# A change to a kernel

A Trainium2 kernel in raw Bass. Each change is traced through the code before it is run; then its result is given, and at the end why.

## The inputs

From the reference program:

~~~python
D_MODEL = 1024
BATCH = 1
SEQ = 256
DEPTH = 2
CTX_LEN = 256
GRID_W = 64
HEAD_DIM = 64
ROPE_THETA = 10000.0
QBLK = 128
EPS = 1e-6
A_HEADS = (D_MODEL // 2) // HEAD_DIM
A_KV_HEADS = A_HEADS // 4
A_WIDTH = A_HEADS * HEAD_DIM
B_WIDTH = D_MODEL - A_WIDTH
CONV_WIDTH = 31
AB_IN = A_WIDTH + 2 * A_KV_HEADS * HEAD_DIM + 2 * B_WIDTH
C_HEADS = (D_MODEL // 2) // HEAD_DIM
C_KV_HEADS = C_HEADS // 4
C_WIDTH = C_HEADS * HEAD_DIM
WINDOW = 128
D_WIDTH = D_MODEL - C_WIDTH
POOL_SIZES = (2, 4, 8, 16)
POOL_GROUP_WIDTH = D_WIDTH // len(POOL_SIZES)
CD_IN = C_WIDTH + 2 * C_KV_HEADS * HEAD_DIM + D_WIDTH
N_EXPERT_GROUPS = 4
EXPERTS_PER_GROUP = 8
N_EXPERTS = N_EXPERT_GROUPS * EXPERTS_PER_GROUP
TOP_K_INNER = 2
D_EXPERT = D_MODEL // 2
MOE_BLOCK = 128
NSA_HEADS = 8
NSA_KV_GROUPS = 1
NSA_HPG = NSA_HEADS // NSA_KV_GROUPS
SB_HEADS = 4
SB_HEAD_DIM = 128
ROPE_THETA_2 = 500000.0
ROT_DIM = HEAD_DIM // 4
CMP_BLOCK = 32
CMP_STRIDE = 16
CMP_HIDDEN = 256
SEL_BLOCK = 64
def setup_inputs(seed=0):
    out = dict(first_inputs(seed))
    for name, value in second_inputs(seed + 1).items():
        if name != "x":
            out[name + "_2"] = value
    return out
def setup_inputs(seed=0):
    import zlib
    import numpy as np
    out = dict(_drawn_inputs(seed))
    spreads = {}
    factors = {'ln1_g': 5.877,
     'q_norm_a': 8.0,
     'k_norm_a': 8.0,
     'conv_b': 13.86,
     'conv_ln_g': 18.039,
     'conv_ln_b': 18.31,
     'q_norm_c': 28.703,
     'k_norm_c': 26.235,
     'sink_c': 8.0,
     'pool_scale': 20.15,
     'rt_grp_b': 33.964,
     'rt_exp_b': 25.531,
     'ln2_g': 4.93,
     'norm_g_2': 2.929,
     'cmp_pe_2': 4.852}
    for name, (base, spread) in spreads.items():
        noise = np.random.default_rng([zlib.crc32(name.encode()), seed]).standard_normal(out[name].shape)
        drawn = base * np.exp(spread * noise) if base else spread * noise
        out[name] = jnp.asarray(drawn.astype(out[name].dtype))
    for name, factor in factors.items():
        out[name] = (out[name] * factor).astype(out[name].dtype)
    return out
~~~

## The kernel

This version passes the check below. Parts that the changes do not touch are left out, as marked.

~~~python
from contextlib import ExitStack
import concourse.bass as bass
from concourse import mybir
F32 = mybir.dt.float32
I32 = mybir.dt.int32
U32 = mybir.dt.uint32
ALU = mybir.AluOpType
ACT = mybir.ActivationFunctionType
AX_X = mybir.AxisListType.X
P = 128
D = 1024
KC = D // P
NX = 256
TG = 2
QT = NX // P
EPS = 1e-6
NEG = -1e30
HEADS = 8
DH = 64
SC_A = DH ** -0.5
QC = HEADS * DH // P
QKC = QC + 1
TAPS = 31
HALO = TAPS // 2
BC = 4
POOLS = (2, 4, 8, 16)
PPAD = 8
NG, NE, DE = 4, 32, 512
EC = DE // P
RL = NG + NE
SLOTS = 64
PAIR = 2 * SLOTS
MAXB = 48
CB, CS = 32, 16
NCMP = (NX - CB) // CS + 1
CPAD = 32
SBH, SBD = 4, 128
SC_B = SBD ** -0.5
FF = 4 * D
IN_W = 512 + 6 * 64 + 24 + 3 * 512 + 2 * D
COL_SB = 512 + 6 * 64 + 24
COL_MG = COL_SB + 3 * 512
TWO_PI = 6.283185307179586
C1 = 6.28125
C2 = 0.0019350051879882812
C3 = TWO_PI - C1 - C2
LINKS2 = 93
MAGIC = 12582912.0
PARAMS = [("cond", 2 * KC), ("mod_b", 2 * 48), ("ln1_g", 2 * KC), ("ln2_g", 2 * KC), ("qn_a", 1), ("kn_a", 1),
          ("conv_w", BC * TAPS), ("conv_b", BC), ("cln_g", BC), ("cln_b", BC), ("qn_c", 1), ("kn_c", 1),
          ("sink", HEADS), ("pool_scale", BC), ("rt_w", 2 * KC * RL), ("rt_b", 2 * RL)]
CONSTS = [("ident", P), ("headones", P), ("rot_a", P), ("swap", P), ("rot_b", P), ("dup0", P), ("dup1", P),
          ("tri_strict", P), ("negtri", P), ("trineg", P), ("band1", P), ("m01", P), ("iota", P),
          ("cos", NX), ("sin", NX), ("maskc", QT * NCMP), ("visc", QT * NCMP), ("invf", 1), ("eps", 1), ("fold", 16)]
LPARAMS = [("norm_g", 4 * KC), ("pe", 2 * (CB // 2)), ("w2", 2 * 2 * 64)]
def offsets(layout):
    out, at = {}, 0
    for name, n in layout:
        out[name] = (at, n)
        at += n
    return out, at
RING = 6
SLAB = 4096
def hybrid_program(nc, xT_in, params_in, consts_in, invcnt_in, lparams_in, pos_in, mod_w, w_in_ab, w_out_ab, w_in_cd,
                   w_out_cd, pool_w, ex_gate, ex_up, ex_down, w_in_2, cmp_w1, w_nsa_o, w_sb_o, w_out_2, w_ff1, w_ff2,
                   outT, y_rows):
    po, n_par = offsets(PARAMS)
    co, n_con = offsets(CONSTS)
    lo, n_lp = offsets(LPARAMS)
    ctx = ExitStack()
    with ctx:
        def sb(name, shape, dt=F32):
            return ctx.enter_context(nc.sbuf_tensor(name, shape, dt))
        def sem(name):
            return ctx.enter_context(nc.semaphore(name))
        ring = sb("ring", [P, RING, SLAB])
        xT = sb("xT", [P, TG, KC, NX])
        hT = sb("hT", [P, TG, KC, NX])
        cat = sb("cat", [P, 8, 512])
        sqb = sb("sqb", [P, 4, 512])
        E = sb("E", [P, 9216])
# ... lines 82 to 87 left out
        stdv = sb("stdv", [P, 512])
# ... lines 89 to 97 left out
        ps = ctx.enter_context(nc.psum_tensor("ps", [P, 8, 512], F32))
        def pc(name, a=0, n=None):
            at, w = po[name]
            return par[:, at + a:at + (w if n is None else a + n)]
        def cc(name):
            at, w = co[name]
            return con[:, at:at + w]
        def lp(name, a, n):
            at, w = lo[name]
            return lpar[:, at + a:at + a + n]
# ... lines 108 to 110 left out
        def e3(at, a, b):
            return E[:, at:at + a * b].rearrange("p (a b) -> p a b", a=a)
# ... lines 113 to 115 left out
        GP = NX + 2 * HALO
        gpad = E[:, 3584:3584 + BC * TG * GP].rearrange("p (c g t) -> p c g t", c=BC, g=TG)
        UP = NX + 2 * PPAD
# ... lines 119 to 124 left out
        NTM = 4
# ... lines 126 to 150 left out
        NEW = MAXB + 2
# ... lines 152 to 160 left out
        kdup = e3(768, 2, NX)
        vsw = e3(1280, QT, P)
        win = [E[:, at:at + 512].rearrange("p (j c) -> p j c", j=CB // 2) for at in (1536, 8704)]
        hrow = sqb[:, 0, :]
        sbv = e3(2048, QT, 512)
        mg = e3(3072, 16, NX)
        ffh = E[:, 0:8192].rearrange("p (c t) -> p c t", c=32)
        onsa = cat[:, 0:2, :].rearrange("p a (b t) -> p (a b) t", b=2)
        osb = cat[:, 2:4, :].rearrange("p a (b t) -> p (a b) t", b=2)
        mixT = cat[:, 4:8, :].rearrange("p a (b t) -> p (a b) t", b=2)
        trig = sb("trig", [P, 2, NX])
        cos2, sin2 = trig[:, 0, :], trig[:, 1, :]
        gates = sb("gates", [P, QT, 24])
# ... lines 174 to 182 left out
        yres = cat[:, 0:4, :].rearrange("p a (b t) -> p (a b) t", b=2)
        cst = sb("cst", [P, 3, QT * HEADS])
        inputs_in = sem("inputs_in")
        slab_in = [sem(f"slab_in{r}") for r in range(RING)]
# ... lines 187 to 197 left out
        h_ready = sem("h_ready")
# ... lines 199 to 280 left out
        wo_mm = sem("wo_mm")
        wo_ev = sem("wo_ev")
        nsq_ready = sem("nsq_ready")
        nss_mm = sem("nss_mm")
        nstd_ready = sem("nstd_ready")
        xo_ready = sem("xo_ready")
        d2chain = sem("d2_chain")
        f1_mm = sem("f1_mm")
        f1_ev = sem("f1_ev")
        ffh_ready = sem("ffh_ready")
        out_stored = sem("out_stored")
        spnop = sem("spnop")
        block = ctx.enter_context(nc.Block())
        n_in = 4
        def rows(w, c0, n):
            return w[:, c0:c0 + n].rearrange("(k p) n -> p k n", p=P)
        mod_slabs = [(rows(mod_w[j // 12], j % 12 * 512, 512), (KC, 512), (mod_mm, j + 1)) for j in range(24)]
# ... lines 298 to 307 left out
        AB_IN, AB_OUT = MOD0, len(stream_a) - 2
        def mod_at(j):
            return j if j < MOD0 else j + 4
        NA, NB_ = len(stream_a), len(stream_b)
        assert NA % RING == 0 and NB_ % RING == 0
        N2 = 36
        USED2 = 31
        def slab(n, shape):
            k, w = shape
            return ring[:, n % RING, 0:k * w].rearrange("p (k w) -> p k w", k=k)
        def slab2_uses(s):
            return (USED2 - s + RING - 1) // RING
        def slab2_count(i, j):
            s = j % RING
            return i * (16 * slab2_uses(s)) + 16 * ((NA + NB_) // RING + j // RING + 1)
        J_IN, J_CMP, J_MG, J_NSA, J_SB, J_OUT, J_F1, J_F2 = 0, 5, 7, 11, 12, 13, 15, 23
        P2N, WON = 34, 16
        def layer_slabs(i):
            win_ = w_in_2[bass.ds(i, 1), :, :].rearrange("a (k p) n -> p (a k) n", p=P)
            wc = cmp_w1[bass.ds(i, 1), :, :, :].rearrange("a v (j p) n -> p (a v) j n", p=P)
            wn = w_nsa_o[bass.ds(i, 1), :, :].rearrange("a (k p) n -> p (a k) n", p=P)
            ws = w_sb_o[bass.ds(i, 1), :, :].rearrange("a (k p) n -> p (a k) n", p=P)
            wo = w_out_2[bass.ds(i, 1), :, :].rearrange("a (k p) n -> p (a k) n", p=P)
            f1 = w_ff1[bass.ds(i, 1), :, :].rearrange("a (k p) n -> p (a k) n", p=P)
            f2 = w_ff2[bass.ds(i, 1), :, :].rearrange("a (k p) n -> p (a k) n", p=P)
            out = [(win_[:, :, 0:512], (KC, 512), (p2_mm, P2N, 4)), (win_[:, :, 512:COL_SB], (KC, COL_SB - 512), (p2_mm, P2N, 8))]
            out += [(win_[:, :, COL_SB + 512 * j:COL_SB + 512 * j + 512], (KC, 512), (p2_mm, P2N, (12, 16, 18)[j])) for j in range(3)]
            out += [(wc[:, v], (CB // 2, 256), (cmp_mm, 4, v + 1)) for v in range(2)]
            out += [(win_[:, :, COL_MG + 512 * j:COL_MG + 512 * j + 512], (KC, 512), (p2_mm, P2N, 22 + 4 * j)) for j in range(4)]
            out += [(wn, (4, D), (y2_mm, KC, KC)), (ws, (4, D), (y2_mm, KC, KC))]
            out += [(wo[:, :, 512 * j:512 * j + 512], (KC, 512), (wo_mm, WON, WON + 4 * j + 4)) for j in range(2)]
            out += [(f1[:, :, 512 * j:512 * j + 512], (KC, 512), (f1_mm, 32, 4 * j + 4)) for j in range(8)]
            out += [(f2[:, :, P * j:P * j + P], (32, P), (wo_mm, WON, WON + KC + j + 1)) for j in range(8)]
            assert len(out) == USED2
            return out
        def expert_loads(l, e):
            g = ex_gate[l][bass.ds(e, 1), :, :].rearrange("a (k p) n -> p (a k) n", p=P)
            u = ex_up[l][bass.ds(e, 1), :, :].rearrange("a (k p) n -> p (a k) n", p=P)
            d = ex_down[l][bass.ds(e, 1), :, :].rearrange("a (k p) n -> p (a k) n", p=P)
            return (g, (KC, DE)), (u, (KC, DE)), (d, (EC, D))
        @block.sync
        def _(sp):
            sp.dma_start(con[:, :], consts_in).then_inc(inputs_in, 16)
            sp.dma_start(par[:, :], params_in).then_inc(inputs_in, 16)
            sp.dma_start(xT[:, :, :, :], xT_in).then_inc(inputs_in, 16)
            sp.dma_start(E[:, 0:NX].bitcast(I32), pos_in).then_inc(inputs_in, 16)
            def static_loads(stream, n0):
                for j, (src, shape, _used) in enumerate(stream):
                    n = n0 + j
                    if j >= RING:
                        s, v = stream[j - RING][2]
                        sp.wait_ge(s, v)
                    sp.dma_start(slab(n, shape), src).then_inc(slab_in[n % RING], 16)
                    if stream is stream_b and j == NB_ - 1:
                        sp.wait_ge(h_ready, 3 * KC)
                        sp.dma_start(invcnt, invcnt_in).then_inc(invcnt_ready, 16)
            def expert_stream(l, before):
# ... lines 365 to 369 left out
                with sp.Fori(0, pairs) as i:
# ... lines 371 to 375 left out
                    for w in range(3):
# ... lines 377 to 381 left out
                        for u in range(2):
                            src, shape = loads[u][w]
                            with sp.If(new[u] > 0):
                                sp.dma_start(slab(2 * w + u, shape), src).then_inc(sems["w_in"][2 * w + u], 16)
                            with sp.Else():
                                sp.sem_inc(sems["w_in"][2 * w + u], 16)
# ... lines 388 to 397 left out
            sp.dma_start(lpars.rearrange("p (a n) -> p a n", a=2), lparams_in.rearrange("a p n -> p a n")).then_inc(lpars_in, 16)
            with sp.Fori(0, 2) as i:
                slabs = layer_slabs(i)
                for j, (src, shape, _used) in enumerate(slabs):
                    if j < RING:
                        last = USED2 - 1 - (USED2 - 1 - j) % RING
                        sp.wait_ge(wo_mm, i * WON + KC + last - J_F2 + 1)
                    else:
                        s, per, v = slabs[j - RING][2]
                        sp.wait_ge(s, i * per + v)
                    sp.sem_inc(spnop, 1)
                    sp.dma_start(slab(j, shape), src).then_inc(slab_in[j % RING], 16)
            sp.wait_ge(xo_ready, 2 * 2 * KC + KC)
            sp.dma_start(outT, xT[:, 0, :, :]).then_inc(out_stored, 16)
            sp.wait_ge(out_stored, 16)
        def g2(row):
            return row.rearrange("p (g t) -> p g t", g=TG)
        def src_of(full, k):
            return xT[:, :, k, :] if full else xT[:, 0, k, :]
        def hsrc(full, k):
            return hT[:, :, k, :] if full else hT[:, 0, k, :]
        def sq_of(full, k):
            return g2(sqb[:, k % 4, :]) if full else sqb[:, k % 4, 0:NX]
        def attention_units(layer):
            if layer == 0:
                return [(3 * h + k, h, k) for h in range(HEADS) for k in range(3)]
            return [(3 * HEADS + 2 * h + k, h, k) for h in range(HEADS) for k in range(2)]
        @block.scalar
        def _(act):
            chain = [0]
            def link(ins):
                chain[0] += 1
                ins.then_inc(achain, 1)
                act.wait_ge(achain, chain[0])
            eps = cc("eps")
            def norm_stats(call, full, ready):
                if not (isinstance(call, int) and call == 0):
                    act.wait_ge(h_ready, call * KC)
                for k in range(KC):
                    ready(k)
                    if k >= 4:
                        act.wait_ge(ssq_mm, call * KC + k - 3)
                    act.activation(sq_of(full, k), src_of(full, k), ACT.Square).then_inc(sq_ready, 1)
                act.wait_ge(ssq_mm, call * KC + KC)
                w = 512 if full else NX
                act.activation(stdv[:, 0:w], ps[:, 7, 0:w], ACT.Sqrt, bias=eps, scale=1.0 / D).then_inc(std_ready, 1)
            def modulate(call, full, scale, shift):
                for k in range(KC):
                    act.wait_ge(xn_ready, call * KC + k + 1)
                    for g in range(TG if full else 1):
                        ins = act.activation(hT[:, g, k, :], hT[:, g, k, :], ACT.Identity, scale=scale(k, g), bias=shift(k, g))
                    ins.then_inc(h_ready, 1)
            def evac(n, dst, src, func=ACT.Copy, **kw):
                act.wait_ge(proj_mm, n + 1)
                act.activation(dst, src, func, **kw).then_inc(proj_ev, 1)
            def qsq(g, c, w):
                act.wait_ge(proj_ev, proj_n["qk"][g])
                if g >= 2:
                    act.wait_ge(qss_mm, g - 1)
                act.activation(sqb[:, g % 2, 0:w], qk[:, c, 0:w], ACT.Square).then_inc(qsq_ready, 1)
            def qstd(g, w):
                act.wait_ge(qss_mm, g + 1)
                if g >= 2:
                    act.wait_ge(rope_ready, g - 1)
                act.activation(sqb[:, 2 + g % 2, 0:w], ps[:, 5, 0:w], ACT.Sqrt, bias=eps, scale=1.0 / DH).then_inc(qstd_ready, 1)
            def attend_exp(n, u, parts, sc):
                act.wait_ge(nb_ready, n + 1)
                for (c0, c1), m in parts:
                    ins = act.activation(prob[:, u, c0:c1], ps[:, u, c0:c1], ACT.Exp, bias=nb[:, u, m:m + 1], scale=sc,
                                         accum_out=sm[:, u, m:m + 1])
                ins.then_inc(ex_ready, 1)
            def attend_pt(n, u, nblk):
                act.wait_ge(tr_mm, n + 1)
                act.activation(probT[:, u, 0:nblk, :], ps[:, 2 + u, 0:nblk * P].rearrange("p (b q) -> p b q", b=nblk),
                               ACT.Copy).then_inc(pt_ready, 1)
# ... lines 473 to 476 left out
            def trig():
                act.wait_ge(trig_ready, 1)
                act.activation(sin2, sin2, ACT.Sin)
                act.activation(cos2, cos2, ACT.Sin).then_inc(trig_done, 1)
# ... lines 481 to 555 left out
            def head_out(unit, layer):
                n, h, kind = unit
                last = kind == 2 if layer == 0 else kind == 1
                if h % 2 == 1 and last:
                    act.wait_ge(pv_mm, n + 1)
                    w = 512 if layer == 0 else NX
                    act.activation(cat[:, h // 2, 0:w], ps[:, 4 + (h // 2) % 2, 0:w], ACT.Copy).then_inc(o_ready, 1)
# ... lines 563 to 576 left out
                def gathered(count):
                    act.wait_ge(sems["xg_mm"], count)
                    act.activation(xg, ps[:, 0:2, :].rearrange("p b (k s) -> p (b k) s", s=PAIR), ACT.Copy).then_inc(sems["xg_ready"], 1)
# ... lines 580 to 596 left out
            def layer2(i):
# ... lines 598 to 600 left out
                def ev2(n, dst, src, func=ACT.Copy, **kw):
                    act.wait_ge(p2_mm, P2N * i + n + 1)
                    return act.activation(dst, src, func, **kw)
# ... lines 604 to 615 left out
                act.wait_ge(cmp_mm, 4 * i + 2)
                act.activation(hrow, ps[:, 6, :], ACT.Copy).then_inc(cmp_ready, 1)
                act.wait_ge(cmp_mm, 4 * i + 3)
                act.activation(hcmp[:, :, :], ps[:, 7, 0:64].rearrange("p (v c) -> p v c", v=4), ACT.Copy).then_inc(cmp_ready, 1)
                act.wait_ge(cmp_ready, 2 * i + 2)
                for q in range(4):
# ... lines 622 to 625 left out
                act.wait_ge(pct_mm, i + 1)
                act.activation(pcT, ps[:, 4, :].rearrange("p (b q) -> p b q", b=4), ACT.Copy).then_inc(pct_ready, 1)
                zp = ps[:, 0:SBH, 0:384]
                act.wait_ge(sbz_mm, i + 1)
# ... lines 630 to 636 left out
                act.wait_ge(sbo_mm, i + 1)
                act.activation(osb, ps[:, 0:SBH, 0:NX], ACT.Copy).then_inc(sb_act, 1)
                for s in range(2 * HEADS + 2):
                    if s < 2 * HEADS:
# ... lines 641 to 648 left out
                    if s >= 2 and (s - 2) % 4 == 3:
                        n, c = 40 + 16 * i + s - 2, (s - 2) // 4
                        act.wait_ge(pv_mm, n + 1)
                        act.activation(onsa[:, c, :], ps[:, 4 + c % 2, 0:NX], ACT.Copy).then_inc(o_ready, 1)
                act.wait_ge(p2_ev, P2N * i + P2N)
                for j in range(KC // 2):
                    m = mg.rearrange("p (b m) t -> p b m t", b=2)[:, :, 2 * j:2 * j + 2, :]
                    act.activation(m, m, ACT.Sigmoid).then_inc(mgs_ready, 1)
                def out_norm(c):
                    for m in range(KC):
                        act.wait_ge(wo_mm, WON + WON * i + KC * c + m + 1)
                        if m >= 4:
                            act.wait_ge(nss_mm, WON * i + KC * c + m - 3)
                        act.activation(yres[:, m, :], ps[:, m % 4, 0:NX], ACT.Copy)
                        act.activation(sqb[:, m % 4, 0:NX], ps[:, m % 4, 0:NX], ACT.Square).then_inc(nsq_ready, 1)
                    act.wait_ge(nss_mm, WON * i + KC * c + KC)
                    act.activation(stdv[:, 0:NX], ps[:, 7, 0:NX], ACT.Sqrt, bias=eps, scale=1.0 / D).then_inc(nstd_ready, 1)
                out_norm(0)
                norm_stats(call + 1, False, lambda k: act.wait_ge(xo_ready, 2 * KC * i + KC + k + 1))
                for m in range(FF // P):
                    act.wait_ge(f1_mm, 32 * i + m + 1)
                    if m >= 4:
                        act.wait_ge(ffh_ready, 32 * i + m - 3)
                    act.activation(sqb[:, m % 4, 0:NX], ps[:, m % 4, 0:NX], ACT.Relu).then_inc(f1_ev, 1)
                out_norm(1)
            with act.Fori(0, 2) as i:
                layer2(i)
        @block.tensor
        def _(pe):
            def take_slab(n, shape):
                pe.wait_ge(slab_in[n % RING], 16 * (n // RING + 1))
                return slab(n, shape)
            def mm_chunk(out, w, m0, rhs, nk=KC, start=True, stop=True):
                for k in range(nk):
                    ins = pe.matmul(out, w[:, k, m0:m0 + P], rhs(k), start=start and k == 0, stop=stop and k == nk - 1)
                return ins
            def square_sum(call, full, k):
                w = 512 if full else NX
                pe.wait_ge(sq_ready, KC * call + k + 1)
                pe.matmul(ps[:, 7, 0:w], ones[:, :], sqb[:, k % 4, 0:w], start=k == 0, stop=k == KC - 1).then_inc(ssq_mm, 1)
            def norm(call, full):
                for k in range(KC):
                    square_sum(call, full, k)
            def mod_sum(j):
                w = take_slab(mod_at(j), (KC, 512))
                if j:
                    pe.wait_ge(mod_ev, j)
                for k in range(KC):
                    q = k % 4
                    ins = pe.matmul(ps[32 * q:32 * q + 32, 6, :], condv[:, k, :], w[:, k, :], start=k < 4, stop=k >= 4)
                ins.then_inc(mod_mm, 1)
            def mod_columns(j):
                pe.wait_ge(mod_ev, j + 1)
                bank, at = (5, 8 * j) if j < MOD0 else (7, 8 * (j - MOD0))
                for m in range(4):
                    ins = pe.matmul(ps[:, bank, at + 2 * m:at + 2 * m + 2], mrow[:, m * P:m * P + P], cc("fold")[:, 0:2], start=True, stop=True)
                ins.then_inc(mod_fold, 1)
            def qss(g, c, w):
                pe.wait_ge(qsq_ready, g + 1)
                if g >= 1:
                    pe.wait_ge(qstd_ready, g)
                pe.matmul(ps[:, 5, 0:w], cc("headones"), sqb[:, g % 2, 0:w], start=True, stop=True).then_inc(qss_mm, 1)
            def qrot(g, c):
                pe.wait_ge(qn_ready, g + 1)
                if g >= 1:
                    pe.wait_ge(rope_ready, g)
                pe.matmul(ps[:, 6, 0:NX], cc("rot_a"), qk[:, c, 0:NX], start=True, stop=True).then_inc(rot_mm, 1)
# ... lines 716 to 726 left out
                def bank_free(n):
                    if n >= 4:
                        pe.wait_ge(proj_ev, base + n - 3)
# ... lines 730 to 758 left out
                def heads_first(m0, m1):
                    w = take_slab(ow, (KC, 512))
                    for m in range(m0, m1):
                        mm_chunk(ps[:, m, 0:wq], w, m * P, lambda k: cat[:, k, 0:wq], 4, stop=False)
# ... lines 763 to 841 left out
            def transposes(n, u, blocks, again):
                pe.wait_ge(pn_ready, n + 1)
                if again:
                    pe.wait_ge(pt_ready, n - 1)
                for b, (c0, c1) in enumerate(blocks):
                    ins = pe.transpose(ps[:, 2 + u, b * P:b * P + P], prob[:, u, c0:c1], ident)
                ins.then_inc(tr_mm, 1)
# ... lines 849 to 852 left out
                def htile(n, k):
                    return hT[:, n // 2, k, (n % 2) * P:(n % 2) * P + P]
# ... lines 855 to 879 left out
                def gather(count):
                    pe.wait_ge(sems["sel_ready"], count)
                    for k in range(KC):
                        for n in range(nt):
                            ins = pe.matmul(ps[:, k // 4, (k % 4) * PAIR:(k % 4 + 1) * PAIR], htok[:, n, k * P:(k + 1) * P], sel[:, n, :],
                                            start=n == 0, stop=n == nt - 1)
                    ins.then_inc(sems["xg_mm"], 1)
# ... lines 887 to 916 left out
                    if n >= 2:
                        pe.wait_ge(x2_ready, t - 1)
                    for k in range(KC):
                        ins = pe.transpose(ps[:, 2 * (n % 2) + k // 4, (k % 4) * P:(k % 4 + 1) * P], yg[:, n, 0, k * P:(k + 1) * P], ident)
                    ins.then_inc(yt_mm, 1)
            pe.sem_inc(wo_mm, WON)
            pe.wait_ge(inputs_in, 16 * n_in)
            pe.wait_ge(setup_done, 2)
            block1(0)
            experts(0)
            block1(1)
            experts(1)
            def layer2(i):
                call = 4 + 2 * i
                def take(j, shape):
                    pe.wait_ge(slab_in[j % RING], slab2_count(i, j))
                    return slab(j, shape)
                hn = lambda k: hT[:, 0, k, :]
                norm(call, False)
                pe.wait_ge(h_ready, KC * call + KC)
                evs = P2N * i
                def bank_free(n):
                    if n >= 4:
                        pe.wait_ge(p2_ev, evs + n - 3)
                def chunks(n, j, count, width=512):
                    w = take(j, (KC, width))
                    for c in range(count):
                        bank_free(n + c)
                        mm_chunk(ps[:, (n + c) % 4, 0:NX], w, c * P, hn).then_inc(p2_mm, 1)
                    return w
                chunks(0, 0, 4)
# ... lines 948 to 1028 left out
                for s in range(2 * HEADS + 2):
                    if s < 2 * HEADS:
# ... lines 1031 to 1038 left out
                        if s >= 2:
                            pe.wait_ge(p2_ev, evs + 18 + s - 1)
                        mm_chunk(ps[:, 6 + s % 2, 0:NX], w, s % 4 * P, hn).then_inc(p2_mm, 1)
                    if 1 <= s <= 2 * HEADS:
                        t = (s - 1) % 2
# ... lines 1044 to 1059 left out
                for m in range(KC):
                    if m >= 4:
                        pe.wait_ge(mix2_ready, KC * i + m - 3)
                    mm_chunk(ps[:, m % 4, 0:NX], wn, m * P, lambda k: onsa[:, k, :], 4)
                    mm_chunk(ps[:, m % 4, NX:512], ws, m * P, lambda k: osb[:, k, :], 4).then_inc(y2_mm, 1)
                def out_norm(c, chunk):
                    for m in range(KC + 1):
                        if m < KC:
                            if m >= 4:
                                pe.wait_ge(nsq_ready, WON * i + KC * c + m - 3)
                            chunk(m).then_inc(wo_mm, 1)
                        if m >= 1:
                            pe.wait_ge(nsq_ready, WON * i + KC * c + m)
                            pe.matmul(ps[:, 7, 0:NX], ones[:, :], sqb[:, (m - 1) % 4, 0:NX], start=m == 1, stop=m == KC).then_inc(nss_mm, 1)
                pe.wait_ge(mix2_ready, KC * i + KC)
                wo = [take(J_OUT + j, (KC, 512)) for j in range(2)]
                out_norm(0, lambda m: mm_chunk(ps[:, m % 4, 0:NX], wo[m // 4], (m % 4) * P, lambda k: mixT[:, k, :]))
                norm(call + 1, False)
                pe.wait_ge(h_ready, KC * call + 2 * KC)
                for j in range(8):
                    w = take(J_F1 + j, (KC, 512))
                    for c in range(4):
                        m = 4 * j + c
                        if m >= 4:
                            pe.wait_ge(f1_ev, 32 * i + m - 3)
                        mm_chunk(ps[:, m % 4, 0:NX], w, c * P, hn).then_inc(f1_mm, 1)
                pe.wait_ge(ffh_ready, 32 * i + 32)
                out_norm(1, lambda m: mm_chunk(ps[:, m % 4, 0:NX], take(J_F2 + m, (32, P)), 0, lambda k: ffh[:, k, :], 32))
            pe.wait_ge(trig_done, 1)
            pe.wait_ge(x2_ready, 6)
            with pe.Fori(0, 2) as i:
                layer2(i)
        @block.vector
        def _(dve):
            chain = [0]
            def link(ins):
                chain[0] += 1
                ins.then_inc(dchain, 1)
                dve.wait_ge(dchain, chain[0])
            def step(ins, back):
                chain[0] += 1
                ins.then_inc(dchain, 1)
                if chain[0] > back:
                    dve.wait_ge(dchain, chain[0] - back)
            iota = cc("iota")
            def norm(call, full, gain=None):
                w = 512 if full else NX
                dve.wait_ge(std_ready, call + 1)
                dve.reciprocal(stdv[:, 0:w], stdv[:, 0:w]).then_inc(rstd_ready, 1)
                dve.wait_ge(rstd_ready, call + 1)
                for k in range(KC):
                    if gain is None:
                        dve.tensor_tensor(hsrc(full, k), src_of(full, k), g2(stdv[:, :]) if full else stdv[:, 0:NX], ALU.mult).then_inc(xn_ready, 1)
                    else:
                        dve.scalar_tensor_tensor(hT[:, 0, k, :], xT[:, 0, k, :], gain(k), stdv[:, 0:NX], ALU.mult, ALU.mult).then_inc(h_ready, 1)
            dve.memset(condv[:, :, :], 0.0)
            dve.memset(gpad, 0.0).then_inc(setup_done, 1)
            dve.memset(ones[:, :], 1.0)
            dve.memset(negones[:, :], -1.0)
            dve.memset(pcp[:, :, :, :], 0.0)
            dve.memset(vblk[:, :, :], 0.0)
            dve.wait_ge(inputs_in, 16 * n_in)
            dve.tensor_scalar(mneg[:, :], cc("m01"), 1.0, -NEG, ALU.subtract, ALU.mult).then_inc(setup_done, 1)
            ang, kf = E[:, NX:2 * NX], E[:, 2 * NX:3 * NX]
            link(dve.tensor_copy(ang, E[:, 0:NX].bitcast(I32)))
# ... lines 1125 to 1135 left out
            def mod_bias(l, m0, m1, bank, at):
                n = m1 - m0
                bias = pc("mod_b", 48 * l + m0, n).unsqueeze(2).broadcast_to([P, n, 2])
                return dve.tensor_tensor(modv[:, l, m0:m1, :], ps[:, bank, at:at + 2 * n].rearrange("p (m c) -> p m c", c=2), bias, ALU.add)
            def mod_scale(dst, l, at, gain):
                g = pc(gain, KC * l, KC).unsqueeze(2).broadcast_to([P, KC, 2])
                return dve.scalar_tensor_tensor(dst[:, l, :, :], modv[:, l, at:at + KC, :], 1.0, g, ALU.add, ALU.mult)
            def modulation_first():
                dve.wait_ge(mod_fold, MOD0)
                link(mod_bias(0, 0, 4 * MOD0, 5, 0))
                mod_scale(scale1, 0, 8, "ln1_g").then_inc(mod_ready, 1)
            def modulation_rest():
                dve.wait_ge(mod_fold, 24)
                mod_bias(0, 4 * MOD0, 48, 7, 0)
                link(mod_bias(1, 0, 48, 7, 2 * (48 - 4 * MOD0)))
                mod_scale(scale2, 0, 32, "ln2_g")
                mod_scale(scale1, 1, 8, "ln1_g")
                mod_scale(scale2, 1, 32, "ln2_g").then_inc(mod_ready, 1)
            def qk_norm(g, c, w, gain):
                r = sqb[:, 2 + g % 2, :]
                dve.wait_ge(qstd_ready, g + 1)
                link(dve.reciprocal(r[:, 0:w], r[:, 0:w]))
                dve.scalar_tensor_tensor(qk[:, c, 0:w], qk[:, c, 0:w], gain, r[:, 0:w], ALU.mult, ALU.mult).then_inc(qn_ready, 1)
                dve.wait_ge(qn_ready, g + 1)
                dve.wait_ge(rot_mm, g + 1)
                dve.tensor_tensor(r[:, 0:NX], ps[:, 6, 0:NX], cc("sin"), ALU.mult)
                link(dve.tensor_tensor(qk[:, c, 0:NX], qk[:, c, 0:NX], cc("cos"), ALU.mult))
                dve.tensor_tensor(qk[:, c, 0:NX], qk[:, c, 0:NX], r[:, 0:NX], ALU.add).then_inc(rope_ready, 1)
            def conv_taps():
                for c0 in (0, 2):
                    for t in range(TAPS):
                        for c in (c0, c0 + 1):
                            acc, src = g2(cat[:, 4 + c, :]), gpad[:, c, :, t:t + NX]
                            w = pc("conv_w", c * TAPS + t, 1)
                            if t == 0:
                                ins = dve.tensor_scalar(acc, src, w, pc("conv_b", c, 1), ALU.mult, ALU.add)
                            else:
                                ins = dve.scalar_tensor_tensor(acc, src, w, acc, ALU.mult, ALU.add)
                            yield ins
            def unit_max(n, u, views, sc):
                dve.wait_ge(sc_mm, n + 1)
                w = views.shape[1]
                return dve.tensor_reduce(mx[:, u, 0:w], views, AX_X, ALU.max), w
# ... lines 1179 to 1340 left out
                def build(count):
                    for n in range(nt):
                        dve.tensor_scalar(sel[:, n, :], iota2, slotf[:, n, 0:1], None, ALU.is_equal).then_inc(sems["moe_chain"], 1)
                    dve.wait_ge(sems["moe_chain"], count + nt)
                    for n in range(nt):
                        dve.scalar_tensor_tensor(sel[:, n, :], iota2, slotf[:, n, 1:2], sel[:, n, :], ALU.is_equal, ALU.add).then_inc(
                            sems["moe_chain"], 1)
                    dve.wait_ge(sems["moe_chain"], count + 2 * nt)
                    dve.tensor_scalar(slotf[:, 0:nt, :], slotf[:, 0:nt, :], float(SLOTS), None, ALU.subtract).then_inc(sems["sel_ready"], 1)
# ... lines 1350 to 1381 left out
            def layer2(i):
                call = 4 + 2 * i
                chain2 = [0]
                def link2(ins):
                    chain2[0] += 1
                    ins.then_inc(d2chain, 1)
                    dve.wait_ge(d2chain, LINKS2 * i + chain2[0])
# ... lines 1389 to 1465 left out
                for m in range(KC):
# ... lines 1467 to 1470 left out
                    dve.tensor_tensor(mixT[:, m, :], mg[:, m, :], mg[:, KC + m, :], ALU.add).then_inc(mix2_ready, 1)
                def out_norm(c):
                    dve.wait_ge(nstd_ready, 2 * i + c + 1)
                    link2(dve.reciprocal(stdv[:, 0:NX], stdv[:, 0:NX]))
                    for k in range(KC):
                        link2(dve.scalar_tensor_tensor(yres[:, k, :], yres[:, k, :], lp("norm_g", (2 * c + 1) * KC + k, 1), stdv[:, 0:NX], ALU.mult, ALU.mult))
                        dve.tensor_tensor(xT[:, 0, k, :], xT[:, 0, k, :], yres[:, k, :], ALU.add).then_inc(xo_ready, 1)
                out_norm(0)
                norm(call + 1, False, lambda k: lp("norm_g", 2 * KC + k, 1))
                for m in range(FF // P):
                    dve.wait_ge(f1_ev, 32 * i + m + 1)
                    r = sqb[:, m % 4, 0:NX]
                    dve.tensor_tensor(ffh[:, m, :], r, r, ALU.mult).then_inc(ffh_ready, 1)
                out_norm(1)
                assert chain2[0] == LINKS2, chain2[0]
            with dve.Fori(0, 2) as i:
                layer2(i)
        @block.gpsimd
        def _(pool):
# ... lines 1490 to 1549 left out
def window_lengths():
    import numpy as np
    t = np.arange(NX)
    inv = [1.0 / (np.clip(t - w // 2 + w, 0, NX) - np.clip(t - w // 2, 0, NX)).astype(np.float32) for w in POOLS]
    return np.ascontiguousarray(np.broadcast_to(np.stack(inv)[None], (P, BC, NX)), np.float32)
def kernel(**inputs):
# ... lines 1556 to 1559 left out
    def cols(v):
        v = v.reshape(-1, v.shape[-1] // P, P)
        return v.transpose(2, 0, 1).reshape(P, -1)
    def fill(v):
        return np.broadcast_to(v.reshape(1, -1), (P, v.size))
    cond = np.stack([a["c"][0], a["c_ctx"]])
    head = lambda v: np.tile(v[0], 2).reshape(P, 1)
# ... lines 1567 to 1595 left out
    args = [nc.dram_tensor(n, v.shape, mybir.dt.from_np(v.dtype), kind="ExternalInput").ap() for n, v in arrays.items()]
    out = nc.dram_tensor("out_T", (P, KC, NX), F32, kind="ExternalOutput").ap()
    y_rows = nc.dram_tensor("y_rows", (MAXB * SLOTS + PAIR, D), F32, kind="Internal").ap()
# ... lines 1599 to 1602 left out
~~~

## The check

Each version is built for the chip and then run in the instruction-level simulator with its race detector on. The run must end, and the outputs must be finite and agree with the reference within bounds. A version can fail by a data race, a semaphore race, a deadlock, NaN or inf, wrong values, a read of memory that it has not written, or a refusal by the build. The simulator fills memory that was never written with NaN and refuses most reads of bytes that still belong to an earlier tile. The race detector takes semaphore waits and drains, with what follows from them, as order. Queue order serves between TensorE's matmuls and transposes, except in the row-tile case below; on another engine it does not order a compute instruction's write after an earlier compute instruction's read, whatever the distance. It also counts as data races, when nothing orders them, two engines on one PSUM bank and 32-partition quadrant, reads included; two matmuls from different row tiles of one tiling mode into one bank and quadrant; and two Pool instructions in which different Q7 cores both read or both write the same 16 partitions, the cores being counted from each operand's start partition. A wait on an engine's compute instruction covers its earlier compute instructions. Most reads of SBUF or PSUM bytes last written under another tensor's name are refused, padding included.

## Change 1, to the kernel above

~~~diff
--- before.py
+++ after.py
@@ -2,6 +2,7 @@
 import concourse.bass as bass
 from concourse import mybir
 F32 = mybir.dt.float32
+FR = mybir.dt.float32r
 I32 = mybir.dt.int32
 U32 = mybir.dt.uint32
 ALU = mybir.AluOpType
@@ -44,7 +45,7 @@
 C1 = 6.28125
 C2 = 0.0019350051879882812
 C3 = TWO_PI - C1 - C2
-LINKS2 = 93
+LINKS2 = 157
 MAGIC = 12582912.0
 PARAMS = [("cond", 2 * KC), ("mod_b", 2 * 48), ("ln1_g", 2 * KC), ("ln2_g", 2 * KC), ("qn_a", 1), ("kn_a", 1),
           ("conv_w", BC * TAPS), ("conv_b", BC), ("cln_g", BC), ("cln_b", BC), ("qn_c", 1), ("kn_c", 1),
@@ -69,8 +70,12 @@
     lo, n_lp = offsets(LPARAMS)
     ctx = ExitStack()
     with ctx:
+        address = {}
         def sb(name, shape, dt=F32):
+            address[name] = -(-nc.sbuf_base // 32) * 32
             return ctx.enter_context(nc.sbuf_tensor(name, shape, dt))
+        def rounded(name, shape, over, column):
+            return nc.alloc_sbuf_tensor_at(name, shape, FR, offset=address[over] + 4 * column)
         def sem(name):
             return ctx.enter_context(nc.semaphore(name))
         ring = sb("ring", [P, RING, SLAB])
@@ -164,7 +169,12 @@
         hrow = sqb[:, 0, :]
         sbv = e3(2048, QT, 512)
         mg = e3(3072, 16, NX)
-        ffh = E[:, 0:8192].rearrange("p (c t) -> p c t", c=32)
+        w_hi = rounded("w_hi", [P, 2, SLAB], "E", 0)
+        w_lo = [rounded(f"w_lo{r}", [P, SLAB], "ring", r * SLAB) for r in range(RING)]
+        hn_hi = rounded("hn_hi", [P, KC, NX], "hT", KC * NX)
+        hn_lo = rounded("hn_lo", [P, KC, NX], "hT", 0)
+        ff_hi = rounded("ff_hi", [P, 8, NX], "xT", KC * NX)
+        ff_lo = rounded("ff_lo", [P, 8, NX], "cat", 4 * 512)
         onsa = cat[:, 0:2, :].rearrange("p a (b t) -> p (a b) t", b=2)
         osb = cat[:, 2:4, :].rearrange("p a (b t) -> p (a b) t", b=2)
         mixT = cat[:, 4:8, :].rearrange("p a (b t) -> p (a b) t", b=2)
@@ -288,6 +298,9 @@
         f1_mm = sem("f1_mm")
         f1_ev = sem("f1_ev")
         ffh_ready = sem("ffh_ready")
+        ffs_ready = sem("ffs_ready")
+        split_ready = sem("split_ready")
+        f2_mm = sem("f2_mm")
         out_stored = sem("out_stored")
         spnop = sem("spnop")
         block = ctx.enter_context(nc.Block())
@@ -320,8 +333,14 @@
         def slab2_count(i, j):
             s = j % RING
             return i * (16 * slab2_uses(s)) + 16 * ((NA + NB_) // RING + j // RING + 1)
-        J_IN, J_CMP, J_MG, J_NSA, J_SB, J_OUT, J_F1, J_F2 = 0, 5, 7, 11, 12, 13, 15, 23
+        J_IN, J_CMP, J_MG, J_NSA, J_SB, J_OUT, J_FF = 0, 5, 7, 11, 12, 13, 15
+        FF_ORDER = [(1, 0)] + [x for j in range(7) for x in ((1, j + 1), (2, j))] + [(2, 7)]
+        FF_OUT = [0, 4, 1, 5, 2, 6, 3, 7]
         P2N, WON = 34, 16
+        def ff_used(w, j):
+            if w == 1:
+                return ((f1_mm, 32, 32 + 4 * j + 4),)
+            return ((f2_mm, 7, 7 + j + 1),) if j < 7 else ((wo_mm, WON, WON + 2 * KC),)
         def layer_slabs(i):
             win_ = w_in_2[bass.ds(i, 1), :, :].rearrange("a (k p) n -> p (a k) n", p=P)
             wc = cmp_w1[bass.ds(i, 1), :, :, :].rearrange("a v (j p) n -> p (a v) j n", p=P)
@@ -336,8 +355,8 @@
             out += [(win_[:, :, COL_MG + 512 * j:COL_MG + 512 * j + 512], (KC, 512), (p2_mm, P2N, 22 + 4 * j)) for j in range(4)]
             out += [(wn, (4, D), (y2_mm, KC, KC)), (ws, (4, D), (y2_mm, KC, KC))]
             out += [(wo[:, :, 512 * j:512 * j + 512], (KC, 512), (wo_mm, WON, WON + 4 * j + 4)) for j in range(2)]
-            out += [(f1[:, :, 512 * j:512 * j + 512], (KC, 512), (f1_mm, 32, 4 * j + 4)) for j in range(8)]
-            out += [(f2[:, :, P * j:P * j + P], (32, P), (wo_mm, WON, WON + KC + j + 1)) for j in range(8)]
+            out += [(f1[:, :, 512 * j:512 * j + 512], (KC, 512)) + ff_used(1, j) if w == 1 else
+                    (f2[:, 4 * j:4 * j + 4, :], (4, D)) + ff_used(2, j) for w, j in FF_ORDER]
             assert len(out) == USED2
             return out
         def expert_loads(l, e):
@@ -401,7 +420,8 @@
                 for j, (src, shape, _used) in enumerate(slabs):
                     if j < RING:
                         last = USED2 - 1 - (USED2 - 1 - j) % RING
-                        sp.wait_ge(wo_mm, i * WON + KC + last - J_F2 + 1)
+                        s, per, v = slabs[last][2]
+                        sp.wait_ge(s, i * per + v - per)
                     else:
                         s, per, v = slabs[j - RING][2]
                         sp.wait_ge(s, i * per + v)
@@ -655,21 +675,26 @@
                     m = mg.rearrange("p (b m) t -> p b m t", b=2)[:, :, 2 * j:2 * j + 2, :]
                     act.activation(m, m, ACT.Sigmoid).then_inc(mgs_ready, 1)
                 def out_norm(c):
-                    for m in range(KC):
-                        act.wait_ge(wo_mm, WON + WON * i + KC * c + m + 1)
-                        if m >= 4:
-                            act.wait_ge(nss_mm, WON * i + KC * c + m - 3)
-                        act.activation(yres[:, m, :], ps[:, m % 4, 0:NX], ACT.Copy)
-                        act.activation(sqb[:, m % 4, 0:NX], ps[:, m % 4, 0:NX], ACT.Square).then_inc(nsq_ready, 1)
+                    for n in range(KC):
+                        m = n if c == 0 else FF_OUT[n]
+                        y = ps[:, m % 4, 0:NX] if c == 0 else ps[:, m % 4, m // 4 * NX:m // 4 * NX + NX]
+                        act.wait_ge(wo_mm, WON + WON * i + KC * c + (n if c == 0 else n | 1) + 1)
+                        if n >= 4:
+                            act.wait_ge(nss_mm, WON * i + KC * c + n - 3)
+                        act.activation(yres[:, m, :], y, ACT.Copy)
+                        act.activation(sqb[:, n % 4, 0:NX], y, ACT.Square).then_inc(nsq_ready, 1)
                     act.wait_ge(nss_mm, WON * i + KC * c + KC)
                     act.activation(stdv[:, 0:NX], ps[:, 7, 0:NX], ACT.Sqrt, bias=eps, scale=1.0 / D).then_inc(nstd_ready, 1)
                 out_norm(0)
                 norm_stats(call + 1, False, lambda k: act.wait_ge(xo_ready, 2 * KC * i + KC + k + 1))
                 for m in range(FF // P):
-                    act.wait_ge(f1_mm, 32 * i + m + 1)
+                    act.wait_ge(f1_mm, 32 * i + 32 + m + 1)
                     if m >= 4:
-                        act.wait_ge(ffh_ready, 32 * i + m - 3)
-                    act.activation(sqb[:, m % 4, 0:NX], ps[:, m % 4, 0:NX], ACT.Relu).then_inc(f1_ev, 1)
+                        act.wait_ge(ffs_ready, 32 * i + m - 3)
+                    r = sqb[:, m % 4, 0:NX]
+                    act.activation(r, ps[:, 4 + m % 4, 0:NX], ACT.Relu).then_inc(f1_ev, 1)
+                    act.wait_ge(f1_ev, 32 * i + m + 1)
+                    act.activation(r, r, ACT.Square).then_inc(ffh_ready, 1)
                 out_norm(1)
             with act.Fori(0, 2) as i:
                 layer2(i)
@@ -920,6 +945,8 @@
                         ins = pe.transpose(ps[:, 2 * (n % 2) + k // 4, (k % 4) * P:(k % 4 + 1) * P], yg[:, n, 0, k * P:(k + 1) * P], ident)
                     ins.then_inc(yt_mm, 1)
             pe.sem_inc(wo_mm, WON)
+            pe.sem_inc(f1_mm, 32)
+            pe.sem_inc(f2_mm, 7)
             pe.wait_ge(inputs_in, 16 * n_in)
             pe.wait_ge(setup_done, 2)
             block1(0)
@@ -1076,15 +1103,39 @@
                 out_norm(0, lambda m: mm_chunk(ps[:, m % 4, 0:NX], wo[m // 4], (m % 4) * P, lambda k: mixT[:, k, :]))
                 norm(call + 1, False)
                 pe.wait_ge(h_ready, KC * call + 2 * KC)
-                for j in range(8):
-                    w = take(J_F1 + j, (KC, 512))
+                def three(out, hi, lo, xhi, xlo, first, last):
+                    pe.matmul(out, hi, xhi, start=first, stop=False)
+                    pe.matmul(out, hi, xlo, start=False, stop=False)
+                    return pe.matmul(out, lo, xhi, start=False, stop=last)
+                def hidden(n, j):
+                    hi, lo = (w.rearrange("p (k w) -> p k w", k=KC) for w in (w_hi[:, n % 2, :], w_lo[(J_FF + n) % RING][:, :]))
                     for c in range(4):
                         m = 4 * j + c
                         if m >= 4:
                             pe.wait_ge(f1_ev, 32 * i + m - 3)
-                        mm_chunk(ps[:, m % 4, 0:NX], w, c * P, hn).then_inc(f1_mm, 1)
-                pe.wait_ge(ffh_ready, 32 * i + 32)
-                out_norm(1, lambda m: mm_chunk(ps[:, m % 4, 0:NX], take(J_F2 + m, (32, P)), 0, lambda k: ffh[:, k, :], 32))
+                        for k in range(KC):
+                            ins = three(ps[:, 4 + m % 4, 0:NX], hi[:, k, c * P:c * P + P], lo[:, k, c * P:c * P + P], hn_hi[:, k, :], hn_lo[:, k, :],
+                                        k == 0, k == KC - 1)
+                        ins.then_inc(f1_mm, 1)
+                def output(n, j, m):
+                    hi, lo = (w.rearrange("p (k w) -> p k w", k=4) for w in (w_hi[:, n % 2, :], w_lo[(J_FF + n) % RING][:, :]))
+                    for k in range(4):
+                        x = (4 * j + k) % 8
+                        ins = three(ps[:, m % 4, m // 4 * NX:m // 4 * NX + NX], hi[:, k, m * P:m * P + P], lo[:, k, m * P:m * P + P],
+                                    ff_hi[:, x, :], ff_lo[:, x, :], j == 0 and k == 0 and m < 4, j == 7 and k == 3 and m >= 4)
+                    return ins
+                for n, (w, j) in enumerate(FF_ORDER):
+                    pe.wait_ge(split_ready, 16 * i + n + 1)
+                    if w == 1:
+                        hidden(n, j)
+                        continue
+                    pe.wait_ge(ffs_ready, 32 * i + 4 * j + 4)
+                    if j < 7:
+                        for m in range(KC):
+                            ins = output(n, j, m)
+                        ins.then_inc(f2_mm, 1)
+                    else:
+                        out_norm(1, lambda m: output(n, j, FF_OUT[m]))
             pe.wait_ge(trig_done, 1)
             pe.wait_ge(x2_ready, 6)
             with pe.Fori(0, 2) as i:
@@ -1102,7 +1153,7 @@
                 if chain[0] > back:
                     dve.wait_ge(dchain, chain[0] - back)
             iota = cc("iota")
-            def norm(call, full, gain=None):
+            def norm(call, full, gain=None, after=None):
                 w = 512 if full else NX
                 dve.wait_ge(std_ready, call + 1)
                 dve.reciprocal(stdv[:, 0:w], stdv[:, 0:w]).then_inc(rstd_ready, 1)
@@ -1111,7 +1162,11 @@
                     if gain is None:
                         dve.tensor_tensor(hsrc(full, k), src_of(full, k), g2(stdv[:, :]) if full else stdv[:, 0:NX], ALU.mult).then_inc(xn_ready, 1)
                     else:
-                        dve.scalar_tensor_tensor(hT[:, 0, k, :], xT[:, 0, k, :], gain(k), stdv[:, 0:NX], ALU.mult, ALU.mult).then_inc(h_ready, 1)
+                        ins = dve.scalar_tensor_tensor(hT[:, 0, k, :], xT[:, 0, k, :], gain(k), stdv[:, 0:NX], ALU.mult, ALU.mult)
+                        if after is None:
+                            ins.then_inc(h_ready, 1)
+                        else:
+                            after(ins, k)
             dve.memset(condv[:, :, :], 0.0)
             dve.memset(gpad, 0.0).then_inc(setup_done, 1)
             dve.memset(ones[:, :], 1.0)
@@ -1475,12 +1530,32 @@
                     for k in range(KC):
                         link2(dve.scalar_tensor_tensor(yres[:, k, :], yres[:, k, :], lp("norm_g", (2 * c + 1) * KC + k, 1), stdv[:, 0:NX], ALU.mult, ALU.mult))
                         dve.tensor_tensor(xT[:, 0, k, :], xT[:, 0, k, :], yres[:, k, :], ALU.add).then_inc(xo_ready, 1)
+                def parts(hi, lo, x):
+                    link2(dve.tensor_copy(hi, x))
+                    return dve.tensor_tensor(lo, x, hi.bitcast(F32), ALU.subtract)
+                def split_slab(n):
+                    j = J_FF + n
+                    dve.wait_ge(slab_in[j % RING], slab2_count(i, j))
+                    if n >= 2:
+                        s, per, v = ff_used(*FF_ORDER[n - 2])[0]
+                        dve.wait_ge(s, i * per + v)
+                    parts(w_hi[:, n % 2, :], w_lo[j % RING][:, :], ring[:, j % RING, :]).then_inc(split_ready, 1)
+                def split_h(ins, k):
+                    link2(ins)
+                    parts(hn_hi[:, k, :], hn_lo[:, k, :], hT[:, 0, k, :]).then_inc(h_ready, 1)
+                for n in range(2):
+                    split_slab(n)
                 out_norm(0)
-                norm(call + 1, False, lambda k: lp("norm_g", 2 * KC + k, 1))
-                for m in range(FF // P):
-                    dve.wait_ge(f1_ev, 32 * i + m + 1)
-                    r = sqb[:, m % 4, 0:NX]
-                    dve.tensor_tensor(ffh[:, m, :], r, r, ALU.mult).then_inc(ffh_ready, 1)
+                norm(call + 1, False, lambda k: lp("norm_g", 2 * KC + k, 1), split_h)
+                for n, (w, j) in enumerate(FF_ORDER):
+                    if w == 1:
+                        if j >= 2:
+                            dve.wait_ge(f2_mm, 7 * i + 7 + j - 1)
+                        for m in range(4 * j, 4 * j + 4):
+                            dve.wait_ge(ffh_ready, 32 * i + m + 1)
+                            parts(ff_hi[:, m % 8, :], ff_lo[:, m % 8, :], sqb[:, m % 4, 0:NX]).then_inc(ffs_ready, 1)
+                    if n + 2 < len(FF_ORDER):
+                        split_slab(n + 2)
                 out_norm(1)
                 assert chain2[0] == LINKS2, chain2[0]
             with dve.Fori(0, 2) as i:
~~~

### Trace

1. Hunks in order.
   - `FR` is added; `LINKS2` goes from 93 to 157.
   - `sb` records addresses, and `rounded` places FR tensors at them.
   - `ffh` goes. `w_hi` covers E 0..8192, `w_lo[r]` ring slot r, `hn_hi` hT[:,1], `hn_lo` hT[:,0], `ff_hi` xT[:,1], `ff_lo` cat[:,4:8].
   - Semaphores `ffs_ready`, `split_ready` and `f2_mm` are added.
   - `FF_ORDER`, `FF_OUT` and `ff_used` are added; the FF slabs are reordered and f2 is cut by rows.
   - SP's first-six wait now uses the recorded last use of the slot.
   - ACT `out_norm` reads half banks; the Relu reads banks 4..7 and a Square follows on ACT.
   - PE primes `f1_mm` by 32 and `f2_mm` by 7, and runs `hidden` and `output` with three matmuls per product.
   - DVE `norm` gains `after`; `parts`, `split_slab` and `split_h` are added, and the ffh loop is replaced.

2. Sizes and names. `w_hi` is 2*4096 = 8192 columns of E's 9216. `hn_*` and `ff_*` are 8*256 = 2048 columns, exactly one half of hT or xT, and cat[:,4:8] is 4*512 = 2048. Column offsets times 4 bytes are right. Each FR tensor is written by `parts` and read under its own name; `hi.bitcast(F32)` stays on that tensor. Is a slab wholly written before `ring[:, j % RING, :]` is read? Shapes (8,512) and (4,1024) are both 4096 columns, so the DMA fills the slot. Later ring slabs are reloaded under the name ring before use.

3. FF_ORDER by hand: n=0 (1,0), 1 (1,1), 2 (2,0), 3 (1,2), 4 (2,1), ... 13 (1,7), 14 (2,6), 15 (2,7). That is 16 slabs, so 15+16 = 31 = `USED2`. The comprehension's conditional yields three-element tuples, since `ff_used` returns a one-element tuple.

4. Can SP block at i=0? For j=0..5, `last` is 30, 25, 26, 27, 28, 29, so n is 15, 10, 11, 12, 13, 14. The waits are wo_mm 32-16 = 16, f2_mm 12-7 = 5, f1_mm 60-32 = 28, f2_mm 6, f1_mm 32, f2_mm 7. The primings 16, 32 and 7 meet all of them. At i=1 slot 1 waits f2_mm 12, that is j=4 of layer 0 done, which was slab 25. This is the correct last reader.

5. Slot reuse inside a layer. Slab 21 (n=6) waits for slab 15's use, f1_mm 32+4. PE reached it only after `split_ready`, so DVE's read of ring and write of w_lo precede the new DMA. The increment sits on the subtract, whose copy was linked. The w_lo write lies exactly over the ring input of a `tensor_tensor`; the Trainium skill's VectorE page gives that instruction no two-port mode, so an identical overlap is read ahead of its own write element by element.

6. w_hi reuse. `split_slab(n)` waits for `ff_used(*FF_ORDER[n - 2])`. n=2 waits f1_mm 36, n=4 waits f2_mm 8, n=15 waits f1_mm 64, each plus the layer's share. Those are the last PE uses of w_hi[n % 2].

7. Does the early split of slabs 0 and 1 overwrite live E? DVE has just read mg, at columns 3072..7168. The last `mixT` instruction reads mg[7] at 4864..5120 and mg[15] at 6912..7168. The first copy writes 0..4096, disjoint from those; the second writes 4096..8192 after the `link2` wait of the first split, and a wait on an engine's compute instruction covers its earlier compute instructions. Earlier reads mg[0..3] lie at least four iterations back; the loop's other lines, 1467 to 1470, are left out. PE readers of E precede the last `y2_mm`, on which the gated products depend, and ACT's Sigmoid precedes the products. The lines that decide the mg[3] read's order are not shown; nothing printed shows a conflict.

8. Could the early split deadlock? Slab 15 needs slab 9's use and slab 16 needs slab 10's, both `p2_mm`. Slabs 11 to 14 are loaded before them. All of these are reached before `mix2_ready` completes.

9. `split_h`. The scaled value is linked, copied to hn_hi[k] with a link, then subtracted in place into hn_lo[k] with `h_ready`. Eight increments per call remain, so PE's `KC * call + 2 * KC` holds. PE reads hn_* only after it.
   Link count: 16 slabs + 2*8 for split_h + 32 hidden chunks = 64, and 93+64 = 157. The assertion holds.

10. The hidden loop. PE m=0..3 write banks 4..7. Bank 7 held the square sum; its Sqrt precedes `std_ready` and so `h_ready`. From m=4 the wait `f1_ev 32i+m-3` frees the bank. ACT waits f1_mm 32i+32+m+1, which matches the priming, runs Relu, waits f1_ev, squares, and increments ffh_ready. From m=4 ACT waits `ffs_ready m-3`, by which DVE has finished both reads of that sqb row. For m below 4 the earlier square sums were awaited by `ssq_mm`.

11. ff_hi and ff_lo reuse. j=2 rewrites rows 0..3 after f2_mm 7i+8, when (2,0) is done; j=7 needs 7i+13, when (2,5), n=12, is done, ahead of (1,7). PE's index `(4 * j + k) % 8` matches DVE's `m % 8`. ff_lo lies over mixT, whose last reader is PE's out_norm(0), before h_ready. yres is the other half of cat.

12. Cycle check. DVE: chunks 0..3, split 2, chunks 4..7, split 3 (after (1,1)), split 4 (after (2,0)), chunks 8..11. PE at n=2 needs split 2 and ffs 4; at n=3 split 3; at n=4 split 4 and ffs 8. Each is produced without PE passing that point. At the tail, split 15 waits (1,7), and PE's n=14 needs split 14, done after (2,5). No cycle.

13. Accumulation with two halves in banks 0..3. At j=0, m=0..3 start and clear the whole bank's bits; m=4..7 use no start and write the other half, overwriting where bits are clear. The PSUM page of the Trainium skill allows this: the first matmul in a bank alone clears, and later groups on disjoint columns overwrite. No further start touches banks 0..3 until the sums are read. Banks 4..7 are separate, so f1's starts do no harm.

14. Output evacuation. PE order is 0,4,1,5,2,6,3,7. ACT n=0 waits for two wo_mm counts, so both halves of bank 0 are finished; n=2 waits 4, n=7 waits 8. PE waits nsq 1 only after chunk 1, nsq 3 only after chunk 3; no block and no ACT read beside a write in one bank. sqb rows: wo_mm follows ffs_ready 32, so DVE has finished with rows 28..31. yres uses m while sqb uses n, and PE's `(m - 1) % 4` follows n.

15. Numbers and legality. Both matmul operands are FR, outputs fp32 of 256 columns. hi*hi + hi*lo + lo*hi omits only lo*lo. f2 rows 4j+k meet hidden chunk 4j+k. Does the second layer need old bytes? xT[:,0] alone is carried and stored; hT[:,0] is rewritten. Whether a left-out view (`lpars`, say) lies in xT[:,1] or hT[:,1] is not printed.

16. Forecast. Every traced semaphore, bank and index closes. The riskiest access is the early w_hi write over E; `link2` and its disjoint first half close the last mg read. What remains is hidden aliasing and builder acceptance of the placed FR tensors. The version is expected to pass.

Verdict before the run: it passes the check (chance of passing: 77 in 100).

### Result

The version passed the check.

## Why change 1 passed

A near version was refused by the build:

~~~text
AssertionError: SBUF tensor w_lo_50 offset=8289 not aligned to 32
  line 1674, in kernel: hybrid_program(nc, *args, out, y_rows)
  line 173, in hybrid_program: w_lo = rounded("w_lo", [P, RING, SLAB], "ring", 0)
  line 78, in rounded: return nc.alloc_sbuf_tensor_at(name, shape, FR, offset=address[over] + 4 * column)
~~~

From that version to this one:

~~~diff
--- before.py
+++ after.py
@@ -73,5 +73,5 @@
         address = {}
         def sb(name, shape, dt=F32):
-            address[name] = nc.sbuf_base
+            address[name] = -(-nc.sbuf_base // 32) * 32
             return ctx.enter_context(nc.sbuf_tensor(name, shape, dt))
         def rounded(name, shape, over, column):
@@ -171,5 +171,5 @@
         mg = e3(3072, 16, NX)
         w_hi = rounded("w_hi", [P, 2, SLAB], "E", 0)
-        w_lo = rounded("w_lo", [P, RING, SLAB], "ring", 0)
+        w_lo = [rounded(f"w_lo{r}", [P, SLAB], "ring", r * SLAB) for r in range(RING)]
         hn_hi = rounded("hn_hi", [P, KC, NX], "hT", KC * NX)
         hn_lo = rounded("hn_lo", [P, KC, NX], "hT", 0)
@@ -1109,5 +1109,5 @@
                     return pe.matmul(out, lo, xhi, start=False, stop=last)
                 def hidden(n, j):
-                    hi, lo = (w.rearrange("p (k w) -> p k w", k=KC) for w in (w_hi[:, n % 2, :], w_lo[:, (J_FF + n) % RING, :]))
+                    hi, lo = (w.rearrange("p (k w) -> p k w", k=KC) for w in (w_hi[:, n % 2, :], w_lo[(J_FF + n) % RING][:, :]))
                     for c in range(4):
                         m = 4 * j + c
@@ -1119,5 +1119,5 @@
                         ins.then_inc(f1_mm, 1)
                 def output(n, j, m):
-                    hi, lo = (w.rearrange("p (k w) -> p k w", k=4) for w in (w_hi[:, n % 2, :], w_lo[:, (J_FF + n) % RING, :]))
+                    hi, lo = (w.rearrange("p (k w) -> p k w", k=4) for w in (w_hi[:, n % 2, :], w_lo[(J_FF + n) % RING][:, :]))
                     for k in range(4):
                         x = (4 * j + k) % 8
@@ -1540,5 +1540,5 @@
                         s, per, v = ff_used(*FF_ORDER[n - 2])[0]
                         dve.wait_ge(s, i * per + v)
-                    parts(w_hi[:, n % 2, :], w_lo[:, j % RING, :], ring[:, j % RING, :]).then_inc(split_ready, 1)
+                    parts(w_hi[:, n % 2, :], w_lo[j % RING][:, :], ring[:, j % RING, :]).then_inc(split_ready, 1)
                 def split_h(ins, k):
                     link2(ins)
~~~

The easiest break is placement: each FR tensor must land exactly on its host tensor, at an address the builder accepts.

The near version stored `address[name] = nc.sbuf_base`. The refusal gives `offset=8289` for `w_lo`, placed over `ring` at column 0, so 8289 is the raw base. It is 259*32 + 1. The rule, 32-byte alignment of a placed tensor, comes from the message. The build stopped there, so that version was not run.

`w_hi` over `"E"` stands one line earlier and was not the one refused, so the recorded base of E was aligned; `ring`, the first `sb` tensor, is the one the message shows off alignment.

`-(-nc.sbuf_base // 32) * 32` turns 8289 into 8320. Every column offset keeps the alignment: `r * SLAB` adds multiples of 16384 bytes, and `KC * NX` and `4 * 512` add 8192. That `sbuf_tensor` itself rounds to 32 is likely and unprinted.

The other printed difference splits `w_lo` into one tensor per ring slot. The message does not show what that prevents; not run alone.

Ordering then holds: `ff_used(*FF_ORDER[n - 2])` guards `w_hi`, and `slab2_count` guards the ring.

On a chip. No chip run of this version is shown, and a pass in the simulator leaves that open.

The trace in hindsight. The forecast was right. Steps 4, 6, 9 and 11 to 14 decide the order: the primings 16, 32 and 7, the 64 added links, and the bank halves recount correctly. Step 2 checked widths and column offsets but did not test the recorded base, the point on which the near version failed; step 16 only leaves "builder acceptance of the placed FR tensors" open. The result settles that doubt, and for this checker the mg[3] order in step 7 and the possible hidden aliasing in step 15. Steps 7 and 15 rested on left-out lines; step 8 assumed the left-out earlier waits behave as their semaphores suggest.

To carry over. When a change places a tensor at a computed SBUF address over an existing one, work out the recorded base as well as the column offset, and check that it is a multiple of 32 and matches where the host tensor really starts.
